# A change to a kernel

A Trainium2 kernel in Tile. Each change is traced through the code before it is run; then its result is given, and at the end why.

## The inputs

From the reference program:

~~~python
D_MODEL = 1024
BATCH = 1
SEQ = 1024
DEPTH = 1
CTX_LEN = 256
GRID_W = 64
GLA_HEADS = 4
GLA_DK = 128
GLA_DV = 256
GLA_KW = GLA_HEADS * GLA_DK
GLA_VW = GLA_HEADS * GLA_DV
GATE_RANK = 16
GATE_NORM = 16.0
CHUNK = 64
ROPE_BASE = 10000.0
POOL_WINDOWS = (2, 4, 8, 16)
POOL_GROUPS = 4
POOL_W = D_MODEL
POOL_GW = POOL_W // POOL_GROUPS
EPS = 1e-6
IN_SPLITS = (GLA_KW, GLA_KW, GLA_VW, GLA_VW, GATE_RANK, GATE_RANK, POOL_W, POOL_W, D_MODEL, D_MODEL)
D_IN = 2 * GLA_KW + 2 * GLA_VW + 2 * GATE_RANK + 2 * POOL_W + 2 * D_MODEL
kernel_name = "hybrid_gla_pool_prefix_dit"
_drawn_inputs = setup_inputs
def setup_inputs(seed: int = 0) -> dict:
    key = jax.random.key(seed)
    ks = jax.random.split(key, 24)
    f32 = jnp.float32
    nrm = lambda k, s, sc: jax.random.normal(k, s, f32) * sc
    return {
        "x": nrm(ks[0], (BATCH, SEQ, D_MODEL), 1.0),
        "c": nrm(ks[1], (BATCH, D_MODEL), 1.0),
        "ctx": nrm(ks[2], (BATCH, CTX_LEN, D_MODEL), 1.0),
        "c_ctx": nrm(ks[3], (D_MODEL,), 1.0),
        "w_mod": nrm(ks[4], (DEPTH, D_MODEL, 3 * D_MODEL), D_MODEL ** -0.5),
        "b_mod": nrm(ks[5], (DEPTH, 3 * D_MODEL), 0.01),
        "norm_g": 1.0 + nrm(ks[6], (DEPTH, D_MODEL), 0.1),
        "w_in": nrm(ks[7], (DEPTH, D_MODEL, D_IN), D_MODEL ** -0.5),
        "w_gate_up_f": nrm(ks[8], (DEPTH, GATE_RANK, GLA_KW), GATE_RANK ** -0.5),
        "b_gate_f": jax.random.uniform(ks[9], (DEPTH, GLA_KW), f32, 1.0, 5.0),
        "w_gate_up_b": nrm(ks[10], (DEPTH, GATE_RANK, GLA_KW), GATE_RANK ** -0.5),
        "b_gate_b": jax.random.uniform(ks[11], (DEPTH, GLA_KW), f32, 1.0, 5.0),
        "gla_norm_g": 1.0 + nrm(ks[12], (DEPTH, GLA_DV), 0.1),
        "w_pool": nrm(ks[13], (DEPTH, POOL_GROUPS, POOL_GW, POOL_GW), POOL_GW ** -0.5),
        "pool_scale": 1.0 + nrm(ks[14], (DEPTH, POOL_W), 0.1),
        "w_branch_a": nrm(ks[15], (DEPTH, GLA_VW, D_MODEL), GLA_VW ** -0.5),
        "w_branch_b": nrm(ks[16], (DEPTH, POOL_W, D_MODEL), POOL_W ** -0.5),
        "w_out": nrm(ks[17], (DEPTH, D_MODEL, D_MODEL), D_MODEL ** -0.5),
        "final_norm_g": 1.0 + nrm(ks[18], (D_MODEL,), 0.1),
    }
def setup_inputs(seed=0):
    import zlib
    import numpy as np
    out = dict(_drawn_inputs(seed))
    spreads = {}
    factors = {'b_mod': 4.914}
    for name, (base, spread) in spreads.items():
        noise = np.random.default_rng([zlib.crc32(name.encode()), seed]).standard_normal(out[name].shape)
        drawn = base * np.exp(spread * noise) if base else spread * noise
        out[name] = __import__('jax').numpy.asarray(drawn.astype(out[name].dtype))
    for name, factor in factors.items():
        out[name] = (out[name] * factor).astype(out[name].dtype)
    return out
~~~

## The kernel

This version passes the check below. Parts that the changes do not touch are left out, as marked.

~~~python
from contextlib import ExitStack, nullcontext
import numpy as np
import concourse.bass as bass
import concourse.tile as tile
from concourse import mybir
from concourse._compat import with_exitstack
F32 = mybir.dt.float32
F32R = mybir.dt.float32r
U8 = mybir.dt.uint8
AF = mybir.ActivationFunctionType
ALU = mybir.AluOpType
P = 128
D = 1024
KT = D // P
L = 1024
LC = 256
NH = 4
HALF = 512
CPH = HALF // P
INV_NORM = 1.0 / 16.0
EPS = 1e-6
LEVELS = (64, 32, 16, 8, 4, 2, 1)
WINDOWS = (2, 4, 8, 16)
PAD = 8
O_Q, O_K, O_V, O_ZA, O_LR, O_UB, O_ZB, O_GA, O_GB = 0, 512, 1024, 2048, 3072, 3104, 4128, 5152, 6176
R_C, R_CC, R_BSH, R_BSC, R_NG, R_PS, R_BF, R_BB, R_GG, N_ROWS = 0, 8, 16, 24, 32, 40, 48, 52, 56, 58
C_ID, C_ONE, C_M, C_CNT, N_CONST = 0, 128, 256, 258, 284
BUFS = dict(h=32, wr=2, wh=4, wl=4, z=2, t8=1, lr=5, s2=8, sw=2, v=8, qk=8, bx=1, A=2, kt=2, S=6, S0=4, on=1,
            dec=4, r2=4)
BANKS = dict(pj=3, sc=2, o=1, st=1, tr=1)
@with_exitstack
def hybrid_kernel(ctx: ExitStack, tc: tile.TileContext, x, ctx_in, rows, w_mod, b_gate_row,
                  w_in, w_up_f, w_up_b, w_pool, w_a, w_b, w_out, fin_g, consts, masks, rope, out):
    nc = tc.nc
    sb = ctx.enter_context(tc.tile_pool(name="sb", bufs=1))
    ps = ctx.enter_context(tc.tile_pool(name="ps", bufs=1, space=bass.MemoryType.PSUM))
    dr = ctx.enter_context(tc.tile_pool(name="dr", bufs=1, space=bass.MemoryType.DRAM))
    n_tiles = [0]
    def T(tag, shape, dt=F32):
        n_tiles[0] += 1
        return sb.tile(shape, dt, name=f"{tag}_{n_tiles[0]}", tag=tag, bufs=BUFS[tag])
    def PT(tag):
        n_tiles[0] += 1
        return ps.tile([P, HALF], F32, name=f"p{tag}_{n_tiles[0]}", tag=tag, bufs=BANKS[tag])
    def const(name, shape, dt=F32):
        return sb.tile(shape, dt, name=name)
    def act(out, in_, func=AF.Copy, **kw):
        return nc.scalar.activation(out, in_, func, **kw)
    def tt(out, a, b, op):
        return nc.vector.tensor_tensor(out=out, in0=a, in1=b, op=op)
    def ts(out, a, s1, op0, s2=None, op1=None):
        if op1 is None:
            return nc.vector.tensor_scalar(out=out, in0=a, scalar1=s1, scalar2=None, op0=op0)
        return nc.vector.tensor_scalar(out=out, in0=a, scalar1=s1, scalar2=s2, op0=op0, op1=op1)
    def stt(out, a, s, b, op0, op1):
        return nc.vector.scalar_tensor_tensor(out=out, in0=a, scalar=s, in1=b, op0=op0, op1=op1)
    def mm(out, lhsT, rhs, start, stop):
        return nc.tensor.matmul(out, lhsT=lhsT, rhs=rhs, start=start, stop=stop)
    def load(out, in_):
        return nc.sync.dma_start(out=out, in_=in_)
    def split(hi, lo, src):
        act(hi, src)
        tt(lo, src, hi.bitcast(F32), ALU.subtract)
    def chunks(ap, n=P):
        return ap.rearrange("p (c n) -> p c n", n=n)
    cst = const("cst", [P, N_CONST])
# ... lines 67 to 69 left out
    m_lo = cst[:, C_M:C_M + 1]
    m_sgn = cst[:, C_M + 1:C_M + 2]
    rows_sb = T("on", [N_ROWS, P])
    load(rows_sb, rows)
    cols = const("cols", [P, N_ROWS])
    pcol = PT("tr")
    nc.tensor.transpose(pcol[:, :N_ROWS], rows_sb, ident[:N_ROWS, :N_ROWS])
    silc = const("silc", [P, KT, 2])
    act(silc.rearrange("p k s -> p s k"), chunks(pcol[:, R_C:R_C + 16], KT), AF.Silu)
    act(cols, pcol[:, :N_ROWS])
    b1 = const("b1", [P, KT])
    ts(b1, cols[:, R_BSC:R_BSC + KT], 1.0, ALU.add)
    mhalf = const("mhalf", [P, 1])
    nc.vector.memset(mhalf, -0.5)
    msk = const("msk", [P, len(LEVELS), P], U8)
    pow_in = const("pow_in", [P, 10])
    rstd0 = const("rstd0", [P, 10])
    ssq = const("ssq", [P, 10, 2])
    junk = T("A", [P, HALF])
    xs = [None] * 10
    def load_x(t):
        tag = "S0" if t < 2 else "v" if t < 6 else ("kt", "S", "s2", "s2")[t - 6]
        loaded.append(t)
        src = ctx_in[t * P:(t + 1) * P] if t < 2 else x[(t - 2) * P:(t - 1) * P]
        xs[t] = [T(tag, [P, HALF]) for dh in range(2)]
        for dh in range(2):
            load(xs[t][dh], src[:, dh * HALF:(dh + 1) * HALF])
    def normalise(t):
        for dh in range(2):
            act(junk, xs[t][dh], AF.Square, accum_out=ssq[:, t, dh:dh + 1])
        tt(pow_in[:, t:t + 1], ssq[:, t, 0:1], ssq[:, t, 1:2], ALU.add)
        ts(pow_in[:, t:t + 1], pow_in[:, t:t + 1], 1.0 / D, ALU.mult, EPS, ALU.add)
        nc.gpsimd.tensor_tensor(out=rstd0[:, t:t + 1], in0=pow_in[:, t:t + 1], in1=mhalf, op=ALU.pow)
        for dh in range(2):
            ts(xs[t][dh], xs[t][dh], rstd0[:, t:t + 1], ALU.mult)
    def low_rank_weights():
        wraw = T("wr", [P, KT, 32])
        load(wraw, w_in[:, O_LR:O_LR + 32].rearrange("(k p) n -> p k n", p=P))
        wlh, wll = T("wh", [P, KT, 32], F32R), T("wl", [P, KT, 32], F32R)
        split(wlh, wll, wraw)
        wlr = T("z", [P, KT, 2, 2, 2, 16], F32R)
        for d in range(2):
            for part, srcw in enumerate((wlh, wll)):
                for rep in range(2):
                    act(wlr[:, :, d, part, rep, :], srcw[:, :, d * 16:(d + 1) * 16].bitcast(F32))
        wup = T("wr", [P, HALF])
        for rep in range(4):
            load(wup[rep * 16:(rep + 1) * 16], w_up_f)
            load(wup[64 + rep * 16:64 + (rep + 1) * 16], w_up_b)
        wup_hi, wup_lo = T("lr", [P, HALF], F32R), T("lr", [P, HALF], F32R)
        split(wup_hi, wup_lo, wup)
        return wlr, wup_hi, wup_lo
    sA = const("sA", [P, KT, 2])
    shA = const("shA", [P, KT, 2])
    pmt = PT("o")
    sil4 = const("sil4", [P, KT, 4])
    nc.gpsimd.memset(sil4, 0.0)
    act(sil4[:, :, 0:2], silc)
    cs4 = const("cs4", [P, KT, 4], F32R)
    split(cs4[:, :, 0:2], cs4[:, :, 2:4], silc)
    def modulate(kt, t0, n, c, ptag):
        pt = PT(ptag)
        for i in range(n // P):
            nc.tensor.transpose(pt[:, i * P:(i + 1) * P],
                                xs[t0 + i][kt // 4][:, (kt % 4) * P:(kt % 4 + 1) * P], ident)
        return pt[:, :n], sA[:, kt, c:c + 1], shA[:, kt, c:c + 1]
    hH = [[None] * KT for _ in range(2)]
    hL = [[None] * KT for _ in range(2)]
    def split_rows(kt, t0, n, c, hi, lo):
        pt, sc_c, sh_c = modulate(kt, t0, n, c, ("sc", "pj")[kt % 2])
        hf = T("s2", [P, n])
        if kt % 2:
            act(hf, pt, AF.Identity, scale=sc_c, bias=sh_c)
            act(hi, hf)
        else:
            act(hi, pt, AF.Identity, scale=sc_c, bias=sh_c)
            ts(hf, pt, sc_c, ALU.mult, sh_c, ALU.add)
        tt(lo, hf, hi.bitcast(F32), ALU.subtract)
    def latent_rows(g, kts):
        for kt in kts:
            hH[g][kt], hL[g][kt] = T("h", [P, HALF], F32R), T("h", [P, HALF], F32R)
            split_rows(kt, 2 + g * 4, HALF, 0, hH[g][kt], hL[g][kt])
    hcH, hcL = [None] * KT, [None] * KT
    def context_rows():
        for kt in range(KT):
            if kt % 2 == 0:
                hc2, lc2 = T("S", [P, 2, LC], F32R), T("v", [P, 2, LC], F32R)
            hcH[kt], hcL[kt] = hc2[:, kt % 2, :], lc2[:, kt % 2, :]
            split_rows(kt, 0, LC, 1, hcH[kt], hcL[kt])
    loaded = []
    for b in range(4):
        s_, half_ = b % 2, b // 2
        c0 = s_ * D + half_ * HALF
        pm = PT("st" if b % 2 else "tr")
        for kt in range(KT):
            w = T("h", [P, HALF])
            load(w, w_mod[kt * P:(kt + 1) * P, c0:c0 + HALF])
            if half_ == 0 and kt % 4 == 3:
                load_x(2 + 2 * b + kt // 4)
                normalise(loaded[-1])
            if kt % (4 - 2 * half_) != 3 - 2 * half_:
                mm(pm[:4], sil4[:, kt, :], w, kt == 0, kt == KT - 1)
                continue
            hi, lo = T("wh", [P, HALF], F32R), T("wl", [P, HALF], F32R)
            split(hi, lo, w)
            mm(pm[:4], cs4[:, kt, :], hi, kt == 0, False)
            mm(pm[:4], cs4[:, kt, :], lo, False, kt == KT - 1)
        mrow = T("on", [4, HALF])
        act(mrow, pm[:4])
        for i in range(4):
            nc.tensor.transpose(pmt[:, b * 16 + i * 4:b * 16 + i * 4 + 4], mrow[:, i * P:(i + 1) * P], ident[:4, :4])
        mv = chunks(pmt[:, b * 16:b * 16 + 16], 4)
        ks = slice(half_ * 4, half_ * 4 + 4)
        col4 = lambda ap: chunks(ap, 1).to_broadcast([P, 4, 2])
        if s_ == 0:
            tt(shA[:, ks, :], mv[:, :, 2:4], col4(cols[:, R_BSH + half_ * 4:R_BSH + half_ * 4 + 4]), ALU.add)
            tt(shA[:, ks, :], shA[:, ks, :], mv[:, :, 0:2], ALU.add)
        else:
            tt(sA[:, ks, :], mv[:, :, 2:4], col4(b1[:, ks]), ALU.add)
            tt(sA[:, ks, :], sA[:, ks, :], mv[:, :, 0:2], ALU.add)
            tt(sA[:, ks, :], sA[:, ks, :], col4(cols[:, R_NG + half_ * 4:R_NG + half_ * 4 + 4]), ALU.mult)
            if half_ == 0:
                latent_rows(0, range(4))
    ahead = [False]
    def wslot(src, shape, col_scale=None):
        _, nk, n = shape
        per = HALF // n
        parts = []
        with tc.high_priority() if ahead[0] else nullcontext():
            raw = T("wr", shape)
            load(raw, src)
            if col_scale is not None:
                tt(raw, raw, col_scale.rearrange("p (k n) -> p k n", k=1).to_broadcast(shape), ALU.mult)
            for k0 in range(0, nk, per):
                kn = min(per, nk - k0)
                hi, lo = T("wh", [P, kn, n], F32R), T("wl", [P, kn, n], F32R)
                split(hi, lo, raw[:, k0:k0 + kn, :])
                parts += [(hi[:, i, :], lo[:, i, :]) for i in range(kn)]
        return parts
    def wcols(w, c0, n=P):
        return w[:, c0:c0 + n].rearrange("(k p) n -> p k n", p=P)
    def wquad(w, c0, col_scale=None):
        parts = []
        for kh in range(2):
            src = w[kh * HALF:(kh + 1) * HALF, c0:c0 + 256]
            parts += wslot(src.rearrange("(k p) n -> p k n", p=P), [P, 4, 256], col_scale)
        return parts
    def proj_t(w, rhs_hi, rhs_lo, n):
        pt = PT("pj")
        nk = len(w)
        for k in range(nk):
            whi, wlo = w[k]
            mm(pt[:, :n], whi, rhs_hi[k], k == 0, False)
            mm(pt[:, :n], whi, rhs_lo[k], False, False)
            mm(pt[:, :n], wlo, rhs_hi[k], False, k == nk - 1)
        return pt
    def proj_n(w, lhs_hi, lhs_lo, tok):
        pt = PT("pj")
        for k in range(KT):
            whi, wlo = w[k]
            mm(pt[:, :256], lhs_hi[k][:, tok], whi, k == 0, False)
            mm(pt[:, :256], lhs_hi[k][:, tok], wlo, False, False)
            mm(pt[:, :256], lhs_lo[k][:, tok], whi, False, k == KT - 1)
        return pt
    R = [None] * 3
    def low_rank(seg, rh, rl):
        n = LC if seg == 0 else HALF
        pt = PT("pj")
        for k in range(KT):
            wl_k = wlr[:, k].rearrange("p d a r n -> p (d a r n)")
            mm(pt[:, :n], wl_k, rh[k], k == 0, False)
            mm(pt[:, :n], wl_k, rl[k], False, k == KT - 1)
        hi_t, t_t = T("sw", [P, HALF], F32R), T("sw", [P, HALF])
        act(hi_t[:, :n], pt[:, :n])
        act(t_t[:, :n], pt[:, :n], scale=m_lo)
        R[seg] = T("lr", [P, HALF], F32R)
        stt(R[seg][:, :n], hi_t[:, :n].bitcast(F32), m_sgn, t_t[:, :n], ALU.mult, ALU.add)
    def gate_in(pt, h, d, seg, n):
        rr = R[seg][64 * d:64 * d + 64, :n]
        for i, w in enumerate((wup_hi, wup_lo)):
            mm(pt, w[64 * d:64 * d + 64, h * P:(h + 1) * P], rr, i == 0, i == 1)
        return cols[:, R_BF + 4 * d + h:R_BF + 4 * d + h + 1]
    def scan(out, src, init):
        nc.vector.tensor_tensor_scan(out=out, data0=ones[:, :out.shape[-1]], data1=src, initial=init,
                                     op0=ALU.mult, op1=ALU.add)
    S0 = [None] * NH
    def ctx_gates():
        e = [T("z", [P, 2, 2, LC]) for _ in range(2)]
        xm = T("bx", [P, 2, 2, 2, LC])
        xm = [xm[:, i] for i in range(2)]
        for h in range(NH):
            pt = PT("o")
            for d in range(2):
                pd = pt[:, d * LC:(d + 1) * LC]
                bcol = gate_in(pd, h, d, 0, LC)
                act(e[h // 2][:, h % 2, d, :], pd, AF.Abs, bias=bcol)
                ts(xm[h // 2][:, h % 2, d, :], pd, bcol, ALU.add, 0.0, ALU.min)
        for t in e:
            act(t, t, AF.Exp, scale=-1.0)
        for t in e:
            act(t, t, AF.Ln, bias=1.0)
        for h in range(NH):
            ls, eh = xm[h // 2][:, h % 2], e[h // 2][:, h % 2]
            tt(ls, ls, eh, ALU.subtract)
            for c in range(2):
                c0, c1 = c * P, (c + 1) * P
                scan(eh[:, 0, c0:c1], ls[:, 0, c0:c1], eh[:, 0, c0 - 1:c0] if c else 0.0)
            scan(eh[:, 1, 1:P], ls[:, 1, 0:P - 1], 0.0)
            scan(eh[:, 1, P:LC], ls[:, 1, P - 1:LC - 1], eh[:, 1, P - 1:P])
        for t in e:
            nc.gpsimd.memset(t[:, :, 1, 0:1], 0.0)
        return [e[h // 2][:, h % 2] for h in range(NH)]
    def transpose_k(src, tag):
        pt = PT("tr")
        for i in range(CPH):
            nc.tensor.transpose(pt[:, i * P:(i + 1) * P], src[i], ident)
        kT = T(tag, [P, CPH, P])
        act(kT, chunks(pt))
        return kT
    def ctx_k(wk):
        kc = T("s2", [P, LC])
        act(kc, proj_t(wk, hcH, hcL, LC)[:, :LC])
        return kc
    def ctx_v(wv):
        vc = T("S", [P, 2, 256])
        for t in range(2):
            act(vc[:, t, :], proj_n(wv, hcH, hcL, slice(t * P, (t + 1) * P))[:, :256])
        return vc
    def weights_k(h):
        return wslot(wcols(w_in, O_K + h * P), [P, KT, P])
    def weights_q(h):
        return wslot(wcols(w_in, O_Q + h * P), [P, KT, P])
    def weights_v(h):
        return wquad(w_in, O_V + h * 256)
    def ctx_state(h, kc, vc):
        bc, xc = e_ctx[h][:, 0, :], e_ctx[h][:, 1, :]
        kk = T("kt", [P, 2, LC])
        tt(kk[:, 0, :], bc[:, LC - 1:LC].to_broadcast([P, LC]), bc, ALU.subtract)
        act(kk[:, 0, :], kk[:, 0, :], AF.Exp, scale=INV_NORM)
        act(kk[:, 1, :], xc, AF.Exp, scale=INV_NORM)
        tt(kk, kk, kc.rearrange("p (d n) -> p d n", d=1).to_broadcast([P, 2, LC]), ALU.mult)
        kT = transpose_k([kk[:, d, t * P:(t + 1) * P] for d in range(2) for t in range(2)], "on")
        pt = PT("st")
        for d in range(2):
            for c in range(2):
                mm(pt[:, d * 256:(d + 1) * 256], kT[:, d * 2 + c, :], vc[:, c, :], c == 0, c == 1)
        S0[h] = T("S0", [P, 2, 256])
        act(S0[h], chunks(pt, 256))
    def rope_apply(pt, hf, scale):
        q = T("qk", [P, HALF])
        act(q, pt, scale=scale)
        sw = T("sw", [P, HALF])
        for a in range(2):
            for b in range(2):
                o = a * 64 + b * 32
                i = a * 64 + (1 - b) * 32
                load(sw[o:o + 32], q[i:i + 32])
        sl = slice(hf * HALF, (hf + 1) * HALF)
        tt(q, q, cosT[:, sl], ALU.mult)
        tt(sw, sw, sinT[:, sl], ALU.mult)
        tt(q, q, sw, ALU.add)
        return q
    def head_v(h, st):
        wv = weights_v(h)
        for t in range(8):
            if t % 2 == 0:
                vt = T("v", [P, 2, 256])
            pt = proj_n(wv, hH[t // CPH], hL[t // CPH], slice((t % CPH) * P, (t % CPH + 1) * P))
            act(vt[:, t % 2, :], pt[:, :256])
            st["v"].append(vt[:, t % 2, :])
        return wv
    def head_k(h, st):
        wk = weights_k(h)
        for hf in range(2):
            st["k"][hf] = rope_apply(proj_t(wk, hH[hf], hL[hf], HALF), hf, 1.0)
        return wk
    def head_q(h, st):
        wq = weights_q(h)
        for hf in range(2):
            st["q"][hf] = rope_apply(proj_t(wq, hH[hf], hL[hf], HALF), hf, float(P) ** -0.5)
    def new_head():
        return {"q": [None, None], "k": [None, None], "v": []}
    DEC_OFF = {2: 0, 4: 256, 8: 384, 16: 448, 32: 480, 64: 496, 128: 504}
    N_DEC = 508
    def outer(t, n):
        return t.rearrange("p (g f n) -> p g f n", f=4, n=n)[:, :, 0:4:3, :]
    def inner(t, n):
        return t.rearrange("p (g f n) -> p g f n", f=4, n=n)[:, :, 1:3, :]
    def level(t, hl):
        t = t.rearrange("p n d -> p (n d)").rearrange("p (g x) -> p g x", x=4 * hl)[:, :, 1:4 * hl - 1]
        return t.rearrange("p g (s r) -> p g s r", s=2)[:, :, :, 0:2 * hl - 1:2]
    def gates(h):
        both = T("bx", [P, 2, 2, HALF])
        e, one = [both[:, hf] for hf in range(2)], [None, None]
        for hf in (1, 0):
            one[hf] = [T("s2", [P, HALF]) for _ in range(2)]
            for d in range(2):
                pt = PT(('o', 'tr', 'sc', 'sc')[2 * hf + d])
                bcol = gate_in(pt, h, d, hf + 1, HALF)
                for t in range(2):
                    a = 0 if d != t else 1
                    src = chunks(pt, 2)[:, :, t:t + 1]
                    act(chunks(e[hf][:, a, :], 2)[:, :, t:t + 1], src, AF.Abs, bias=bcol)
                    ts(chunks(one[hf][a], 2)[:, :, t:t + 1], src, bcol, ALU.add, 0.0, ALU.min)
        act(both, both, AF.Exp, scale=-1.0)
        act(both, both, AF.Ln, bias=1.0)
        for hf in (1, 0):
            for a in range(2):
                tt(one[hf][a], one[hf][a], e[hf][:, a, :], ALU.subtract)
            src = one[hf]
            for hl in (2, 4, 8, 16, 32, 64, 128):
                n = HALF // hl
                dst = [e[hf][:, a, DEC_OFF[hl]:DEC_OFF[hl] + n] for a in range(2)]
                for a in range(2):
                    tt(dst[a].rearrange("p (g f n) -> p g f n", f=2, n=1), outer(src[a], 1), inner(src[1 - a], 1),
                       ALU.add)
                src = dst
        for hf in (1, 0):
            for a in range(2):
                act(one[hf][a], one[hf][a], AF.Exp, scale=INV_NORM)
        act(both[:, :, :, :N_DEC], both[:, :, :, :N_DEC], AF.Exp, scale=INV_NORM)
        return one, e
    def level_scores(hl, A, q, k):
        pl = PT("sc")
        n = P // (2 * hl)
        for c in range(CPH):
            mm(pl[:, c * P:(c + 1) * P], k[:, c * P:(c + 1) * P], level(q, hl)[:, c * n:(c + 1) * n], True, True)
        li = LEVELS.index(hl)
        nc.vector.copy_predicated(A, msk[:, li:li + 1, :].to_broadcast([P, CPH, P]), chunks(pl))
    def double_q(hl, t, dec):
        t = level(t, hl)
        dec = dec.rearrange("p (g s n) -> p g s n", s=2, n=1)[:, :, ::-1, :]
        tt(t, t, dec.to_broadcast([P, HALF // (2 * hl), 2, hl]), ALU.mult)
    def double_k(hl, cur, rest, dec):
        shape = [P, HALF // (4 * hl), 2, hl]
        new = T("s2", [P, HALF])
        (nc.vector.tensor_copy if hl < 1 else act)(inner(new, hl), inner(rest, hl))
        tt(outer(new, hl), outer(cur, hl), inner(dec, 1).to_broadcast(shape), ALU.mult)
        tt(inner(rest, hl), inner(cur, hl), outer(dec, 1).to_broadcast(shape), ALU.mult)
        return new
    def head_scores(h, st, decays):
        one, e = decays
        res = [None, None]
        for hf in (1, 0):
            q, k = st["q"][hf], st["k"][hf]
            A = T("A", [P, CPH, P])
            pd = PT("sc")
            for c in range(CPH):
                cs = slice(c * P, (c + 1) * P)
                mm(pd[:, cs], k[:, cs], q[:, cs], True, True)
            stt(A, chunks(pd), 2.0, ident.rearrange("p (c n) -> p c n", c=1).to_broadcast([P, CPH, P]),
                ALU.mult, ALU.mult)
            qd = T("z", [P, L + 2 * PAD])[:, :L].rearrange("p (n d) -> p n d", d=2)
            q2 = q.rearrange("p (g s n) -> p g s n", s=2, n=1)
            tt(level(qd, 1), q2, one[hf][0].rearrange("p (g s n) -> p g s n", s=2, n=1), ALU.mult)
            tt(qd.rearrange("p (g s) d -> p g (s d)", s=2)[:, :, 0:4:3], chunks(q, 2), chunks(one[hf][1], 2), ALU.mult)
            ck = k
            dec = one[hf]
            for hl in LEVELS[::-1]:
                level_scores(hl, A, qd, ck)
                ck = double_k(hl, ck, k, dec[0])
                double_q(hl, qd, dec[1])
                dec = [e[hf][:, a, DEC_OFF[2 * hl]:DEC_OFF[2 * hl] + HALF // (2 * hl)] for a in range(2)]
            dc = T("dec", [P, 2, CPH])
            act(dc, e[hf][:, :, DEC_OFF[P]:N_DEC])
            by_chunk = []
            for c in range(CPH):
                cs, o = slice(c * P, (c + 1) * P), c % 2
                by_chunk.append((qd[:, cs, 0], qd[:, cs, 1], (ck, k)[o][:, cs], (k, ck)[o][:, cs],
                                 dc[:, 1 - o, c:c + 1], dc[:, o, c:c + 1]))
            res[hf] = A, list(zip(*by_chunk))
        return res
    def gla(h, st, decays):
        v = st["v"]
        ST = [T("S", [P, 2, 256]) for _ in range(6)]
        slots = [t[:, i, :] for t in ST for i in range(2)]
        Sb = slots[:7] + [S0[h][:, 1, :]]
        Sf = [S0[h][:, 0, :]] + slots[7:11] + slots[:3]
        scores = head_scores(h, st, decays)
        for hf in (1, 0):
            _, (_, _, _, kb, _, db) = scores[hf]
            kT = transpose_k(kb, "kt")
            for c in range(CPH - 1, -1, -1):
                ch = hf * CPH + c
                if ch == 0:
                    continue
                if c % 2 == 1:
                    pt = chunks(PT("st"), 256)
                mm(pt[:, c % 2, :], kT[:, c, :], v[ch], True, True)
                stt(Sb[ch - 1], Sb[ch], db[c], pt[:, c % 2, :], ALU.mult, ALU.add)
        for hf in range(2):
            A, (qf, qb, kf, _, df, _) = scores[hf]
            kT = transpose_k(kf, "kt")
            for c in range(CPH):
                ch = hf * CPH + c
                if ch == 7:
                    continue
                if c % 2 == 0:
                    pt = chunks(PT("st"), 256)
                mm(pt[:, c % 2, :], kT[:, c, :], v[ch], True, True)
                stt(Sf[ch + 1], Sf[ch], df[c], pt[:, c % 2, :], ALU.mult, ALU.add)
            for cp in range(2):
                po = chunks(PT(('o', 'sc', 'tr', 'o')[2 * hf + cp]), 256)
                on = T(('sw', 'sw', 'A', 'on')[2 * hf + cp], [P, 2, 256])
                r2 = T("r2", [P, 3, 2])
                for j in range(2):
                    c = cp * 2 + j
                    ch = hf * CPH + c
                    mm(po[:, j, :], A[:, c, :], v[ch], True, False)
                    mm(po[:, j, :], qf[c], Sf[ch], False, False)
                    mm(po[:, j, :], qb[c], Sb[ch], False, True)
                    act(on[:, j, :], po[:, j, :], AF.Square, accum_out=r2[:, 0, j:j + 1])
                ts(r2[:, 1, :], r2[:, 0, :], 1.0 / 256, ALU.mult, EPS, ALU.add)
                nc.gpsimd.tensor_tensor(out=r2[:, 2, :], in0=r2[:, 1, :], in1=mhalf.to_broadcast([P, 2]), op=ALU.pow)
                for j in range(2):
                    act(on[:, j, :], po[:, j, :], scale=r2[:, 2, j:j + 1])
                c0 = hf * CPH + cp * 2
                load(o_dram[h][c0:c0 + 2].rearrange("c p n -> p c n"), on)
    wlr, wup_hi, wup_lo = low_rank_weights()
    st = new_head()
    wk, wq = weights_k(0), weights_q(0)
    for t in (6, 7, 8, 9):
        load_x(t)
    rope_t = T("t8", [P, 2, L])
    load(rope_t, rope)
    cosT, sinT = rope_t[:, 0, :], rope_t[:, 1, :]
    for t in (0, 1):
        load_x(t)
    msk_f = T("bx", [P, len(LEVELS), P])
    load(msk_f, masks)
    def half_head(hf):
        st["k"][hf] = rope_apply(proj_t(wk, hH[hf], hL[hf], HALF), hf, 1.0)
        st["q"][hf] = rope_apply(proj_t(wq, hH[hf], hL[hf], HALF), hf, float(P) ** -0.5)
    latent_rows(0, range(4, KT))
    half_head(0)
    for t in (6, 7, 8, 9):
        normalise(t)
    low_rank(1, hH[0], hL[0])
    latent_rows(1, range(0, KT))
    half_head(1)
    low_rank(2, hH[1], hL[1])
    for t in (0, 1):
        normalise(t)
    context_rows()
    low_rank(0, hcH, hcL)
    kc = ctx_k(wk)
    e_ctx = ctx_gates()
    nc.vector.tensor_copy(msk, msk_f)
    decays = gates(0)
    wv = head_v(0, st)
    ctx_state(0, kc, ctx_v(wv))
    ahead[0] = True
    for h in range(1, NH):
        ctx_state(h, ctx_k(weights_k(h)), ctx_v(weights_v(h)))
    o_dram = [dr.tile([KT, P, 256], F32, name=f"o{h}") for h in range(NH)]
    ga_dram = [dr.tile([P, L], F32, name=f"ga{i}") for i in range(2 * NH)]
    for h in range(NH):
        gla(h, st, decays)
        if h + 1 < NH:
            st = new_head()
            decays = gates(h + 1)
            head_k(h + 1, st)
            head_q(h + 1, st)
            head_v(h + 1, st)
    def pool_gate(g):
        zb = [[None, None], [None, None]]
        for m in range(2):
            wz = wslot(wcols(w_in, O_ZB + g * 256 + m * P), [P, KT, P])
            for hf in range(2):
                zb[m][hf] = T("qk", [P, HALF])
                act(zb[m][hf], proj_t(wz, hH[hf], hL[hf], HALF), AF.Silu)
        return zb
    OPS = ("R11", "T2", "T3", "T1", "R21", "T4", "R22")
    gb_dram = [{n: dr.tile([P, HALF], F32, name=f"gb{g}_{n}") for n in OPS} for g in range(4)]
    cnt0 = [C_CNT + sum(WINDOWS[:g]) - g for g in range(4)]
    def pool_pad():
        u = T("t8", [P, 2, L + 2 * PAD])
        nc.gpsimd.memset(u[:, :, :PAD], 0.0)
        nc.gpsimd.memset(u[:, :, PAD + L:], 0.0)
        return u
    def pool_u(g):
        u = pool_pad()
        for m in range(2):
            wu = wslot(wcols(w_in, O_UB + g * 256 + m * P), [P, KT, P])
            for hf in range(2):
                act(u[:, m, PAD + hf * HALF:PAD + (hf + 1) * HALF], proj_t(wu, hH[hf], hL[hf], HALF))
        return u
    def pool_diff(g, u):
        w = WINDOWS[g]
        half = w // 2
        s = [T("z", [P, L + 2 * PAD]) for _ in range(2)]
        a, b = 1, PAD + L + 7
        tt(s[0][:, a:b], u[:, a - 1:b - 1], u[:, a:b], ALU.add)
        cur, step = 0, 1
        while step * 2 < w:
            a, b = a + step, b - step
            tt(s[1 - cur][:, a:b], s[cur][:, a - step:b - step], s[cur][:, a + step:b + step], ALU.add)
            cur, step = 1 - cur, step * 2
        sv = s[cur][:, PAD:PAD + L]
        for c0, n, t0 in ((cnt0[g], half, 0), (cnt0[g] + half, half - 1, L - half + 1)):
            if n:
                tt(sv[:, t0:t0 + n], sv[:, t0:t0 + n], cst[:, c0:c0 + n], ALU.mult)
        stt(sv, sv, 1.0 / w, u[:, PAD:PAD + L], ALU.mult, ALU.subtract)
        res = []
        for hf in range(2):
            res.append((T("s2", [P, HALF], F32R), T("s2", [P, HALF], F32R)))
            split(*res[hf], sv[:, hf * HALF:(hf + 1) * HALF])
        return res
    def block_values(g, r11, r12, r22, r21):
# ... lines 579 to 590 left out
    def pool_mix(g, d, zb):
        wp = wslot(w_pool[g].rearrange("(k p) n -> p k n", p=P), [P, 2, 256])
        for m in range(2):
            kt = 2 * g + m
            wpm = [tuple(t[:, m * P:(m + 1) * P] for t in pair) for pair in wp]
            for hf in range(2):
                pt = proj_t(wpm, [d[i][hf][0] for i in range(2)], [d[i][hf][1] for i in range(2)], HALF)
                z_ = zb[m][hf]
                stt(z_, pt, cols[:, R_PS + kt:R_PS + kt + 1], z_, ALU.mult, ALU.mult)
        block_values(g, zb[0][0], zb[0][1], zb[1][1], zb[1][0])
    half_tile = {}
    def slot2(tag, dt=F32R):
        if tag in ("t8", "bx"):
            if (tag, dt) in half_tile:
                row = half_tile.pop((tag, dt))[:, 1, :]
            else:
                half_tile[tag, dt] = T(tag, [P, 2, L + (2 * PAD if tag == "t8" else 0)], dt)
                row = half_tile[tag, dt][:, 0, :]
            return row[:, :HALF], row[:, HALF:L]
        if tag == "z":
            big = T("z", [P, L + 2 * PAD], dt)
            return big[:, :HALF], big[:, HALF:L]
        return T(tag, [P, HALF], dt), T(tag, [P, HALF], dt)
    def half(ap, hf):
        return ap[:, hf * HALF:(hf + 1) * HALF]
    def f(t):
        return t.bitcast(F32)
    def block_operands(o, val):
        def put(n, v):
            if n not in o:
                o[n] = slot2(tags[n])
                split(*o[n], v)
        r11, r12, r22, r21, tags = val
        put("R11", r11)
# ... lines 625 to 633 left out
    def operands_h(g, tags, temps):
        k0, k1 = 2 * g, 2 * g + 1
        o = {"R11": (hH[0][k0], hL[0][k0]), "R21": (hH[0][k1], hL[0][k1]), "R22": (hH[1][k1], hL[1][k1])}
        val = [T(t, [P, HALF]) for t in temps]
        for v, (hf, kt) in zip(val, ((0, k0), (1, k0), (1, k1), (0, k1))):
            tt(v, f(hH[hf][kt]), f(hL[hf][kt]), ALU.add)
        return block_operands(o, val + [tags])
    def operands_dram(src, tags):
        o = {}
        for n in OPS:
            raw = T("qk", [P, HALF])
            load(raw, src[n])
            o[n] = slot2(tags[n])
            split(*o[n], raw)
        return o
    n_pieces = [0]
    piece_tag = ["h"]
    def block_weights(w, c0):
        raw = [T("wr", [P, 4, 256]) for _ in range(2)]
        for j in range(2):
            load(raw[j], w[:, c0:c0 + 256].rearrange("(g j p) n -> j p g n", j=2, p=P)[j])
        (l11, l21), (l12, l22) = [(r[:, :, :P], r[:, :, P:]) for r in raw]
        def piece():
            n_pieces[0] += 1
            th, tl = (("wh", "wl"), ("wh", "wl"), (piece_tag[0],) * 2)[n_pieces[0] % 3]
            return T(th, [P, 4, P], F32R), T(tl, [P, 4, P], F32R)
        res = {}
        def put(n, v):
            res[n] = piece()
            split(*res[n], v)
        put("L11", l11)
        s1 = T("on", [P, 4, P])
# ... lines 666 to 676 left out
    PRODUCTS = (("L11", "R11"), ("S2", "T2"), ("S3", "T3"), ("S1", "T1"), ("L12", "R21"), ("L22", "T4"), ("S4", "R22"))
    BANK_CYCLE = ("pj", "sc", "pj", "sc", "pj")
    n_banks = [0]
    def block_product(w, c0, ops, outs, post, by_rows=False, pre=None):
        with tc.high_priority():
            wt = block_weights(w, c0)
        if pre:
            pre()
        (o11, o12), (o21, o22) = outs
        def part(pt, i, g):
            (a_hi, a_lo), (x_hi, x_lo) = wt[PRODUCTS[i][0]], ops[g][PRODUCTS[i][1]]
            mm(pt, a_hi[:, g, :], x_hi, g == 0, False)
            mm(pt, a_hi[:, g, :], x_lo, False, False)
            mm(pt, a_lo[:, g, :], x_hi, False, g == 3)
        def take(pt, i):
            if i == 0:
# ... lines 693 to 704 left out
            elif i == 5:
                tt(o21, o21, pt, ALU.add)
                post(1, 0)
            else:
                tt(o12, o12, pt, ALU.add)
                post(0, 1)
        if by_rows:
            banks = [PT(t) for t in ("pj", "pj", "pj", "sc", "sc", "o", "st")]
            for g in range(4):
                for i in range(7):
# ... lines 715 to 726 left out
    order = (1,0,2,3)
    def pool_gate_blocks(g, by_rows=False):
        outs = [[T("qk", [P, HALF]) for _ in range(2)] for _ in range(2)]
        block_product(w_in, O_ZB + g * 256, h_ops, outs,
                      lambda m, hf: act(outs[m][hf], outs[m][hf], AF.Silu), by_rows)
        return outs
    def pool_u_blocks(g, by_rows=False):
        u = pool_pad()
        outs = [[u[:, m, PAD + hf * HALF:PAD + (hf + 1) * HALF] for hf in range(2)] for m in range(2)]
        block_product(w_in, O_UB + g * 256, h_ops, outs, lambda m, hf: None, by_rows)
        return u
    def add_h_ops():
        k = len(h_ops)
        h_ops.append(operands_h(k, {n: t[k] for n, t in h_tags.items()},
                                ("A", "A", "sw", "sw") if k < 3 else ("wh", "wh", "wl", "wl")))
    def out_tiles(tag="s2"):
        return [[T(tag, [P, HALF]) for _ in range(2)] for _ in range(2)]
    sg_dram = [[dr.tile([P, L], F32, name=f"sg{i}_{m}") for m in range(KT)] for i in range(2)]
    def gate_pair(i, mp, tag="s2"):
        outs = out_tiles(tag)
        def post(m, hf):
            act(outs[m][hf], outs[m][hf], AF.Sigmoid)
            load(half(sg_dram[i][2 * mp + m], hf), outs[m][hf])
        block_product(w_in, (O_GB, O_GA)[i] + mp * 256, h_ops, outs, post)
# ... lines 751 to 771 left out
    def release_order(tags):
        return [tags[n][g] for n in OPS for g in range(4)]
    def op_tags(lists):
        return {n: [lists[g][i] for g in range(4)] for i, n in enumerate(OPS)}
# ... lines 776 to 778 left out
    mb_dram = [dr.tile([P, L], F32, name=f"mb{m}") for m in range(KT)]
# ... lines 780 to 782 left out
    def gb_operands(g):
        return operands_dram(gb_dram[g], {n: b_tags[n][g] for n in OPS})
    def gated_heads(h):
        outs, o_in = out_tiles(), {}
        def pre():
            for m, hf in ((1, 1), (0, 0), (1, 0), (0, 1)):
                o_in[m, hf] = T("qk", [P, CPH, P])
                load(o_in[m, hf], o_dram[h][hf * CPH:(hf + 1) * CPH, :, m * P:(m + 1) * P].rearrange("c p n -> p c n"))
        def post(m, hf):
            act(outs[m][hf], outs[m][hf], AF.Silu)
            pt = PT(('tr', 'o', 'st', 'sc')[2 * m + hf])
            for c in range(CPH):
                nc.tensor.transpose(pt[:, c * P:(c + 1) * P], o_in[m, hf][:, c, :], ident)
            stt(outs[m][hf], pt, cols[:, R_GG + m:R_GG + m + 1], outs[m][hf], ALU.mult, ALU.mult)
            load(half(ga_dram[2 * h + m], hf), outs[m][hf])
# ... lines 798 to 808 left out
    def pool_out(mp):
        outs, sg = out_tiles(), {}
        def pre():
            for m, hf in ((1, 1), (0, 0), (1, 0), (0, 1)):
                sg[m, hf] = T("qk", [P, HALF])
                load(sg[m, hf], half(sg_dram[0][2 * mp + m], hf))
        def post(m, hf):
            tt(outs[m][hf], outs[m][hf], sg[m, hf], ALU.mult)
            load(half(mb_dram[2 * mp + m], hf), outs[m][hf])
        block_product(w_b, mp * 256, gb_ops, outs, post, mp == 0, pre)
# ... lines 819 to 825 left out
    for kt in range(KT):
        for hf in range(2):
# ... lines 828 to 837 left out
        for hf in range(2):
# ... lines 839 to 858 left out
        for hf in range(2):
# ... lines 860 to 870 left out
    def finish(t, yv, fgv):
        ts(yst[:, t, 1:2], yss[:, t, 3:4], 1.0 / D, ALU.mult, yst[:, t, 0:1], ALU.add)
        nc.gpsimd.tensor_tensor(out=yst[:, t, 2:3], in0=yst[:, t, 1:2], in1=mhalf, op=ALU.pow)
        tt(yv, yv, fgv, ALU.mult)
        for dh in range(2):
            if dh:
                act(y[t][dh], y[t][dh], scale=yst[:, t, 2:3])
            else:
                ts(y[t][dh], y[t][dh], yst[:, t, 2:3], ALU.mult)
            load(out[t * P:(t + 1) * P, dh * HALF:(dh + 1) * HALF], y[t][dh])
# ... lines 881 to 904 left out
    c0 = C_CNT
# ... lines 906 to 912 left out
    masks = np.zeros((P, len(LEVELS), P), np.float32)
    for n, h in enumerate(LEVELS):
        same = (i[:, None] // (2 * h)) == (i[None, :] // (2 * h))
# ... lines 916 to 929 left out
def kernel(**inputs):
    import concourse.bacc as bacc
    from concourse.bass_utils import run_bass_kernel_spmd
    def get(name):
        return np.ascontiguousarray(inputs[name])
# ... lines 935 to 939 left out
    cst, masks, rope = shape_constants()
# ... lines 941 to 948 left out
    args = [nc.dram_tensor(n, a.shape, mybir.dt.from_np(a.dtype), kind="ExternalInput").ap()
            for n, a in arrays.items()]
    args.append(nc.dram_tensor("out", (L, D), F32, kind="ExternalOutput").ap())
# ... lines 952 to 956 left out
~~~

## The check

Each version is built for the chip and then run in the instruction-level simulator with its race detector on. The run must end, and the outputs must be finite and agree with the reference within bounds. A version can fail by a data race, a semaphore race, a deadlock, NaN or inf, wrong values, a read of memory that it has not written, or a refusal by the build. The simulator fills memory that was never written with NaN and refuses most reads of bytes that still belong to an earlier tile. Tile gives a tile its slot at its first write; tiles of one tag take their slots in the order in which the code first writes them, while other ready work may be reordered; a deadlock over slots is found when the kernel is built. The race detector takes semaphore waits and drains, with what follows from them, as order. Queue order serves between TensorE's matmuls and transposes, except in the row-tile case below; on another engine it does not order a compute instruction's write after an earlier compute instruction's read, whatever the distance. It also counts as data races, when nothing orders them, two engines on one PSUM bank and 32-partition quadrant, reads included; two matmuls from different row tiles of one tiling mode into one bank and quadrant; and two Pool instructions in which different Q7 cores both read or both write the same 16 partitions, the cores being counted from each operand's start partition. A wait on an engine's compute instruction covers its earlier compute instructions. Most reads of SBUF or PSUM bytes last written under another tensor's name are refused, padding included.

## Change 1, to the kernel above

~~~diff
--- before.py
+++ after.py
@@ -88,8 +88,7 @@
     junk = T("A", [P, HALF])
     xs = [None] * 10
     def load_x(t):
-        tag = "S0" if t < 2 else "v" if t < 6 else ("kt", "S", "s2", "s2")[t - 6]
-        loaded.append(t)
+        tag = "S0" if t < 2 else "v" if t < 6 else "kt" if t == 6 else "S"
         src = ctx_in[t * P:(t + 1) * P] if t < 2 else x[(t - 2) * P:(t - 1) * P]
         xs[t] = [T(tag, [P, HALF]) for dh in range(2)]
         for dh in range(2):
@@ -103,7 +102,7 @@
         for dh in range(2):
             ts(xs[t][dh], xs[t][dh], rstd0[:, t:t + 1], ALU.mult)
     def low_rank_weights():
-        wraw = T("wr", [P, KT, 32])
+        wraw = T("A", [P, KT, 32])
         load(wraw, w_in[:, O_LR:O_LR + 32].rearrange("(k p) n -> p k n", p=P))
         wlh, wll = T("wh", [P, KT, 32], F32R), T("wl", [P, KT, 32], F32R)
         split(wlh, wll, wraw)
@@ -112,10 +111,10 @@
             for part, srcw in enumerate((wlh, wll)):
                 for rep in range(2):
                     act(wlr[:, :, d, part, rep, :], srcw[:, :, d * 16:(d + 1) * 16].bitcast(F32))
-        wup = T("wr", [P, HALF])
-        for rep in range(4):
-            load(wup[rep * 16:(rep + 1) * 16], w_up_f)
-            load(wup[64 + rep * 16:64 + (rep + 1) * 16], w_up_b)
+        wup = T("sw", [P, HALF])
+        for d, src in enumerate((w_up_f, w_up_b)):
+            load(wup[64 * d:64 * d + 64],
+                 src.rearrange("(a r) n -> a r n", a=1).to_broadcast([4, 16, HALF]))
         wup_hi, wup_lo = T("lr", [P, HALF], F32R), T("lr", [P, HALF], F32R)
         split(wup_hi, wup_lo, wup)
         return wlr, wup_hi, wup_lo
@@ -136,7 +135,7 @@
     hH = [[None] * KT for _ in range(2)]
     hL = [[None] * KT for _ in range(2)]
     def split_rows(kt, t0, n, c, hi, lo):
-        pt, sc_c, sh_c = modulate(kt, t0, n, c, ("sc", "pj")[kt % 2])
+        pt, sc_c, sh_c = modulate(kt, t0, n, c, "sc")
         hf = T("s2", [P, n])
         if kt % 2:
             act(hf, pt, AF.Identity, scale=sc_c, bias=sh_c)
@@ -156,24 +155,24 @@
                 hc2, lc2 = T("S", [P, 2, LC], F32R), T("v", [P, 2, LC], F32R)
             hcH[kt], hcL[kt] = hc2[:, kt % 2, :], lc2[:, kt % 2, :]
             split_rows(kt, 0, LC, 1, hcH[kt], hcL[kt])
-    loaded = []
-    for b in range(4):
-        s_, half_ = b % 2, b // 2
-        c0 = s_ * D + half_ * HALF
-        pm = PT("st" if b % 2 else "tr")
-        for kt in range(KT):
-            w = T("h", [P, HALF])
-            load(w, w_mod[kt * P:(kt + 1) * P, c0:c0 + HALF])
-            if half_ == 0 and kt % 4 == 3:
-                load_x(2 + 2 * b + kt // 4)
-                normalise(loaded[-1])
-            if kt % (4 - 2 * half_) != 3 - 2 * half_:
+    def mod_load(b, kts):
+        c0 = (b % 2) * D + (b // 2) * HALF
+        ws = []
+        for kt in kts:
+            ws.append(T("h", [P, HALF]))
+            load(ws[-1], w_mod[kt * P:(kt + 1) * P, c0:c0 + HALF])
+        return ws
+    def mod_part(b, pm, ws, kts):
+        for w, kt in zip(ws, kts):
+            if kt % (4, 2)[b // 2] != (3, 1)[b // 2]:
                 mm(pm[:4], sil4[:, kt, :], w, kt == 0, kt == KT - 1)
                 continue
             hi, lo = T("wh", [P, HALF], F32R), T("wl", [P, HALF], F32R)
             split(hi, lo, w)
             mm(pm[:4], cs4[:, kt, :], hi, kt == 0, False)
             mm(pm[:4], cs4[:, kt, :], lo, False, kt == KT - 1)
+    def mod_finish(b, pm):
+        s_, half_ = b % 2, b // 2
         mrow = T("on", [4, HALF])
         act(mrow, pm[:4])
         for i in range(4):
@@ -188,8 +187,16 @@
             tt(sA[:, ks, :], mv[:, :, 2:4], col4(b1[:, ks]), ALU.add)
             tt(sA[:, ks, :], sA[:, ks, :], mv[:, :, 0:2], ALU.add)
             tt(sA[:, ks, :], sA[:, ks, :], col4(cols[:, R_NG + half_ * 4:R_NG + half_ * 4 + 4]), ALU.mult)
-            if half_ == 0:
-                latent_rows(0, range(4))
+    x_after = {(0, 3): 2, (0, 7): 3, (1, 1): 4, (1, 4): 5}
+    for b in range(2):
+        pm = PT("st" if b % 2 else "tr")
+        for kt in range(KT):
+            ws = mod_load(b, [kt])
+            if (b, kt) in x_after:
+                load_x(x_after[b, kt])
+                normalise(x_after[b, kt])
+            mod_part(b, pm, ws, [kt])
+        mod_finish(b, pm)
     ahead = [False]
     def wslot(src, shape, col_scale=None):
         _, nk, n = shape
@@ -297,8 +304,6 @@
         return vc
     def weights_k(h):
         return wslot(wcols(w_in, O_K + h * P), [P, KT, P])
-    def weights_q(h):
-        return wslot(wcols(w_in, O_Q + h * P), [P, KT, P])
     def weights_v(h):
         return wquad(w_in, O_V + h * 256)
     def ctx_state(h, kc, vc):
@@ -329,9 +334,9 @@
         tt(sw, sw, sinT[:, sl], ALU.mult)
         tt(q, q, sw, ALU.add)
         return q
-    def head_v(h, st):
-        wv = weights_v(h)
-        for t in range(8):
+    def head_v(h, st, hf=None, wv=None):
+        wv = wv or weights_v(h)
+        for t in range(8) if hf is None else range(hf * CPH, hf * CPH + CPH):
             if t % 2 == 0:
                 vt = T("v", [P, 2, 256])
             pt = proj_n(wv, hH[t // CPH], hL[t // CPH], slice((t % CPH) * P, (t % CPH + 1) * P))
@@ -344,7 +349,7 @@
             st["k"][hf] = rope_apply(proj_t(wk, hH[hf], hL[hf], HALF), hf, 1.0)
         return wk
     def head_q(h, st):
-        wq = weights_q(h)
+        wq = wslot(wcols(w_in, O_Q + h * P), [P, KT, P])
         for hf in range(2):
             st["q"][hf] = rope_apply(proj_t(wq, hH[hf], hL[hf], HALF), hf, float(P) ** -0.5)
     def new_head():
@@ -485,38 +490,77 @@
                     act(on[:, j, :], po[:, j, :], scale=r2[:, 2, j:j + 1])
                 c0 = hf * CPH + cp * 2
                 load(o_dram[h][c0:c0 + 2].rearrange("c p n -> p c n"), on)
+    def head_weights(c0, tiles):
+        raw = T("wr", [P, KT, P])
+        load(raw, wcols(w_in, c0))
+        def go():
+            for i in range(2):
+                split(*tiles[i], raw[:, 4 * i:4 * i + 4, :])
+            return [tuple(t[:, k, :] for t in tiles[i]) for i in range(2) for k in range(4)]
+        return go
+    def proj_part(pt, w, hf, kts):
+        for k in kts:
+            whi, wlo = w[k]
+            mm(pt, whi, hH[hf][k], k == 0, False)
+            mm(pt, whi, hL[hf][k], False, False)
+            mm(pt, wlo, hH[hf][k], False, k == KT - 1)
+    st = new_head()
+    kbig = T("bx", [P, 2, KT, P], F32R)
+    k_go = head_weights(O_K, [(kbig[:, 0, 4 * i:4 * i + 4], kbig[:, 1, 4 * i:4 * i + 4]) for i in range(2)])
+    ws2 = mod_load(2, range(KT))
+    q_go = head_weights(O_Q, [(T("s2", [P, 4, P], F32R), T("s2", [P, 4, P], F32R)) for i in range(2)])
+    ws3 = mod_load(3, range(KT))
     wlr, wup_hi, wup_lo = low_rank_weights()
-    st = new_head()
-    wk, wq = weights_k(0), weights_q(0)
+    latent_rows(0, range(4))
+    pm2, pm3 = PT("tr"), PT("st")
+    mod_part(2, pm2, ws2[:4], range(4))
+    wk = k_go()
+    mod_part(2, pm2, ws2[4:], range(4, KT))
+    pk, pq = PT("pj"), PT("pj")
+    proj_part(pk, wk, 0, range(4))
+    mod_finish(2, pm2)
+    mod_part(3, pm3, ws3[:4], range(4))
+    wq = q_go()
+    mod_part(3, pm3, ws3[4:], range(4, KT))
+    mod_finish(3, pm3)
+    proj_part(pq, wq, 0, range(4))
     for t in (6, 7, 8, 9):
         load_x(t)
+    latent_rows(0, range(4, KT))
+    proj_part(pk, wk, 0, range(4, KT))
     rope_t = T("t8", [P, 2, L])
     load(rope_t, rope)
     cosT, sinT = rope_t[:, 0, :], rope_t[:, 1, :]
+    proj_part(pq, wq, 0, range(4, KT))
+    for t in (6, 7):
+        normalise(t)
+    st["k"][0] = rope_apply(pk, 0, 1.0)
+    wv = weights_v(0)
+    for t in (8, 9):
+        normalise(t)
+    st["q"][0] = rope_apply(pq, 0, float(P) ** -0.5)
+    head_v(0, st, 0, wv)
+    low_rank(1, hH[0], hL[0])
+    latent_rows(1, range(0, KT))
     for t in (0, 1):
         load_x(t)
-    msk_f = T("bx", [P, len(LEVELS), P])
-    load(msk_f, masks)
-    def half_head(hf):
-        st["k"][hf] = rope_apply(proj_t(wk, hH[hf], hL[hf], HALF), hf, 1.0)
-        st["q"][hf] = rope_apply(proj_t(wq, hH[hf], hL[hf], HALF), hf, float(P) ** -0.5)
-    latent_rows(0, range(4, KT))
-    half_head(0)
-    for t in (6, 7, 8, 9):
-        normalise(t)
-    low_rank(1, hH[0], hL[0])
-    latent_rows(1, range(0, KT))
-    half_head(1)
+    msk_f = T("z", [P, L + 2 * PAD])[:, :len(LEVELS) * P]
+    load(msk_f, masks.rearrange("p a b -> p (a b)"))
+    pk, pq = PT("pj"), PT("pj")
+    proj_part(pk, wk, 1, range(KT))
+    st["k"][1] = rope_apply(pk, 1, 1.0)
+    proj_part(pq, wq, 1, range(KT))
+    st["q"][1] = rope_apply(pq, 1, float(P) ** -0.5)
     low_rank(2, hH[1], hL[1])
     for t in (0, 1):
         normalise(t)
+    head_v(0, st, 1, wv)
     context_rows()
     low_rank(0, hcH, hcL)
     kc = ctx_k(wk)
+    decays = gates(0)
+    nc.vector.tensor_copy(msk, chunks(msk_f))
     e_ctx = ctx_gates()
-    nc.vector.tensor_copy(msk, msk_f)
-    decays = gates(0)
-    wv = head_v(0, st)
     ctx_state(0, kc, ctx_v(wv))
     ahead[0] = True
     for h in range(1, NH):
~~~

### Trace

1. The hunks, in order.
 - `load_x`: tags change; x7 to x9 move to "S", x6 stays in "kt"; `loaded` goes.
 - `low_rank_weights`: `wraw` moves to "A", `wup` to "sw"; eight loads become two broadcast loads.
 - `split_rows`: the PSUM tag is always "sc".
 - The modulation loop becomes `mod_load`, `mod_part` and `mod_finish`; b = 0, 1 run at once, b = 2, 3 later.
 - `weights_q` is folded into `head_q`; `head_v` takes `hf` and `wv`.
 - `head_weights` and `proj_part` are new; head 0 K weights sit in `kbig`, tag "bx", Q weights in four "s2" tiles.
 - The start is reordered: `msk_f` goes to "z", `head_v(0)` is split by half, and `gates(0)` comes before `ctx_gates()`.

2. `x_after` against the old order. The old b = 0 loop loaded x2, x3 at kt = 3, 7; b = 1 loaded x4, x5. The new map loads x2, x3, x4, x5 at (0,3), (0,7), (1,1), (1,4). Each makes two "v" tiles, eight in all, for `v=8`. `latent_rows(0, range(4))` reads xs[2..5] after all four. Nothing is missing.

3. Modulation selection. `(4, 2)[b // 2]` and `(3, 1)[b // 2]` give 4, 3 for b = 0, 1 and 2, 1 for b = 2, 3, the same as `4 - 2*half_` and `3 - 2*half_`. The kt = 0 matmul starts and kt = 7 stops with the `lo` product. For b = 2, `mod_part` runs over `ws2[:4]`, then `ws2[4:]` with kt 4 to 7, so the group stays whole. `latent_rows(0, range(4))` needs sA, shA of ks 0:4 only, written by b = 0, 1; `latent_rows(0, range(4, KT))` follows `mod_finish(3, pm3)`, which writes ks 4:8.

4. "h" has 32 slots. b = 0, 1 use 16 transient tiles, and `ws2`, `ws3` take 16. The first latent rows want 8, served by the tiles of b = 0, 1. The next 8 (kt 4 to 7) take the rest of those. The final 16 for hH[1], hL[1] wait for `ws2`, `ws3`, read by `mod_part` earlier in the code. No cycle there.

5. PSUM. `pmt` holds "o" until `mod_finish(3)`; `pm2` and `pm3` hold "tr" and "st". `pk`, `pq` hold two of three "pj" banks, while `split_rows` uses "sc" only. The interleaved groups are in different banks, so one start flag does not clear another's bits; the Trainium skill's PSUM page puts that clearing at a 2 KiB bank by quadrants. `head_v` and `low_rank` use the third bank or those freed by `rope_apply`.

6. Broadcast load. `src.rearrange("(a r) n -> a r n", a=1).to_broadcast([4, 16, HALF])` names 64 rows of 512, source side DRAM, into `wup[64d:64d+64]`. Row rep·16 + r receives source row r, as before. The two sides differ in rank at equal element counts; no printed line says the builder refuses that. A repeated source is allowed by the skill's DMA rules.

7. "wh"/"wl". `weights_v(0)` makes per = 2, so two parts per half, four tiles of each tag, filling `wh=4`, `wl=4`. They live until `ctx_v(wv)`. Between, `wk` reads "bx" and `wq` reads "s2", and `low_rank` reads "z", so nobody asks for a fifth. The next user is `weights_k(1)`, after `ctx_v`. This closes.

8. "A", "sw", "s2", "v", "S". `junk` and `wraw` fill `A=2`; the next A tiles come in `gla`. `wup` shares "sw" with rope tiles and is read by its split beforehand. "s2" holds four Q tiles until `proj_part(pq, wq, 1, ...)`; then `kc` plus four `one` tiles make five of eight. "v": four tiles for head 0 plus four `lc2` make eight. "S": six for x7 to x9, freed by `latent_rows(1)`, then four `hc2` and `vc`. All fit.

9. "z" has two slots. `wlr` and `msk_f` hold them until `low_rank(0)` and the copy `nc.vector.tensor_copy(msk, chunks(msk_f))`. After that `ctx_gates` asks for two: `e = [T("z", [P, 2, 2, LC]) for _ in range(2)]`. Both sources are released without help from `ctx_gates`. The next "z" tile is `qd` in `head_scores`.

10. "bx" has one slot. Its first writes, in order: `kbig`, `both` in `gates(0)`, `xm` in `ctx_gates`. `kbig` is last read by `kc = ctx_k(wk)`, so `both` obtains the slot. What releases `both`? `gates` returns `e = [both[:, hf] ...]` as part of `decays`, read in `head_scores`: `dec = [e[hf][:, a, DEC_OFF[2 * hl]:...]]` and `act(dc, e[hf][:, :, DEC_OFF[P]:N_DEC])`. These are in `gla(0, st, decays)`, after `ctx_gates`. In the old order `ctx_gates` came first and `xm` was finished with before `both` was written.

11. Could `head_scores(0)` run ahead and free the slot? Its instructions may be reordered, but `double_q` with those decays works on `qd = T("z", ...)`, whose first write follows e[0] and e[1] in tag order. Both "z" slots belong to `e` once written, and `qd` needs one of them released. Tile e[0] is read by `tt(ls, ls, eh, ALU.subtract)`, where `ls` is `xm`, then by `ctx_state`. Those need `xm` written by `ts(xm[...], pd, bcol, ALU.add, 0.0, ALU.min)`, which needs the "bx" slot.

12. The ring: `xm` waits for the release of `both`; that waits for `double_k`/`double_q` of `head_scores(0)`; those wait for `qd`; `qd` waits for an `e_ctx` tile; that waits for `xm`. The counts are `bx=1` and `z=2`, unchanged by the diff. No engine choice or timing opens it.

13. Remaining places. `msk` is written before `level_scores` reads it. `chunks(msk_f)` gives [P, 7, 128] from 896 columns, matching `msk`. `head_v` by halves appends v[0..3], then v[4..7], in order. The unseen lines do not touch this ring.

14. Weighing. The one possible earlier stop is the broadcast load's rank, and nothing printed makes it a fault. The ring over "bx" and "z" is certain on every schedule and should be found while the kernel is built. The forecast is a deadlock over slots, with `xm` unable to get the slot held by head 0's decays.

Verdict before the run: it deadlocks (chance of passing: 3 in 100).

### Result

The version deadlocked.

~~~text
DeadlockException: Deadlock detected!
Tile t8_779_4439 (needed by I-4440, InstMemset from kernel.py::591) is waiting for a slot of tag 't8' of pool 'sb' (bufs=1); all of that tag's slots are held by t8_133_510.
Tile po_254_1231 (needed by I-1232, InstMatmult from kernel.py::58) is waiting for a slot of tag 'o' of pool 'ps' (bufs=1); all of that tag's slots are held by po_253_1222.
Tile bx_252_1221 (needed by I-1226, InstTensorScalarPtr from kernel.py::54) is waiting for a slot of tag 'bx' of pool 'sb' (bufs=1); all of that tag's slots are held by bx_241_1146.
Tile S_307_1542 (needed by I-1568, InstActivation from kernel.py::48) is waiting for a slot of tag 'S' of pool 'sb' (bufs=6); all of that tag's slots are held by S_211_1032, S_217_1048, S_223_1064, S_229_1080, S_257_1284, S_282_1413.
Tile s2_350_1777 (needed by I-1779, InstTensorTensor from kernel.py::50) is waiting for a slot of tag 's2' of pool 'sb' (bufs=8); all of that tag's slots are held by s2_239_1119, s2_242_1147, s2_243_1148, s2_246_1163, s2_247_1164, s2_270_1366, s2_295_1495, s2_320_1624.
Tile ppj_334_1698 (needed by I-1699, InstMatmult from kernel.py::58) is waiting for a slot of tag 'pj' of pool 'ps' (bufs=3); all of that tag's slots are held by ppj_308_1543, ppj_309_1569, ppj_333_1672.
Tile wh_420_2141 (needed by I-2143, InstActivation from kernel.py::48) is waiting for a slot of tag 'wh' of pool 'sb' (bufs=4); all of that tag's slots are held by wh_323_1653, wh_325_1657, wh_328_1663, wh_330_1667.
Tile wr_441_2299 (needed by I-2300, InstDMACopy from kernel.py::60) is waiting for a slot of tag 'wr' of pool 'sb' (bufs=2); all of that tag's slots are held by wr_419_2139, wr_430_2219.
If the tiles on a line above must be live at the same time, raise bufs= for their tag or give some of them another tag.
  line 996, in kernel: with tile.TileContext(nc) as tc:
~~~

## Trying a fix

Steps 10 to 12 found this ring: `bx_252_1221` is `xm`, and `bx_241_1146` is `both`, kept by head 0's `decays` in the only "bx" slot. The line `decays = gates(0)` must follow `e_ctx = ctx_gates()`, so that `xm` is finished first; the `msk` copy stays ahead.

~~~diff
--- before.py
+++ after.py
@@ -559,7 +559,7 @@
     low_rank(0, hcH, hcL)
     kc = ctx_k(wk)
-    decays = gates(0)
     nc.vector.tensor_copy(msk, chunks(msk_f))
     e_ctx = ctx_gates()
+    decays = gates(0)
     ctx_state(0, kc, ctx_v(wv))
     ahead[0] = True
~~~

The "bx" order becomes `kbig`, `xm`, `both`: `ctx_k(wk)` frees the first, the subtractions and scans of `ctx_gates` the second. Both "z" slots come free through `low_rank(0)` and the mask copy; `qd` then waits only for `ctx_state`, which needs no "bx" tile. No tile or byte is added. The counts for "s2", "v" and "S" still fit, so the remaining risk is a fault in the broadcast load or the interleaved start that the deadlock hid. Chance of passing: 88 in 100.

The patched version passed the check.

The run confirms that `xm` before `both` ends the deadlock; the patched version was not run on a chip. The patch cures the fault for the check and gives up only `gates(0)` ahead of `ctx_gates()`; the earlier mask copy stays. In the forecast, "then waits only for `ctx_state`" holds for the slot of `qd`; its inputs also come from `decays`. The other hunks passed together, none tested alone.

## Why change 1 failed

The rule that decides the case is that tiles of one tag are first written in the order in which the code writes them, and that a tile which finds every slot of its tag taken waits for the last use of a tile that holds one. The order comes from the check's statement on slots, the wait from the message.

On a chip. The build stops while the instructions are being ordered, so no program exists and nothing reaches a chip.

The trace in hindsight. One detail of step 1 is false: it says that x7 moves to "S", but the old tuple `("kt", "S", "s2", "s2")` already gave x7 that tag, and only x8 and x9 move there from "s2". Nothing later rests on it. The forecast was right, by the real cause: steps 10 to 12 decided it. Step 8 counts five of eight "s2" tiles, correct where it stops, but leaves out the three later `kc`, which with the first `kc` and the four `one` tiles make eight. The `new` tile of `double_k` waits behind them, and `ctx_state`, which releases them, waits for `e_ctx`; that is a second way round to the same `xm`. The patched version keeps the broadcast loads of `wup`, so the doubt of step 6 about their rank is settled: the builder accepts them.

To carry over. When calls that take tiles of one tag are reordered, find the last use of every tile, returned views included, and check that a slot can come free without anything that the tile waiting for it must produce.
